# A change to a kernel

A Trainium2 kernel in raw Bass. Each change is traced through the code before it is run; then its result is given, and at the end why.

## The inputs

From the reference program:

~~~python
D_MODEL = 1024
BATCH = 1
SEQ = 512
DEPTH = 4
N_MIXERS = 3
N_A_LAYERS = (DEPTH + 2) // 3
N_B_LAYERS = (DEPTH + 1) // 3
N_C_LAYERS = DEPTH // 3
NORM_EPS = 1e-6
NEG_BIG = -1e30
LB_FLOOR = 1e-30
A_WIDTH = D_MODEL
A_HEAD_DIM = 128
A_HEADS = A_WIDTH // A_HEAD_DIM
A_CHUNK = 64
B_HEAD_DIM = 64
B_HEADS = D_MODEL // B_HEAD_DIM
B_WIDTH = B_HEADS * B_HEAD_DIM
DILATED_GROUPS = ((128, 1), (512, 4), (2048, 16))
B_N_GROUPS = len(DILATED_GROUPS)
ALIBI_MAX_EXP = 8.0
C_WIDTH = D_MODEL
C_CHUNK = 128
C_GROUPS = 8
C_GROUP_DIM = C_WIDTH // C_GROUPS
kernel_name = 'hybrid_hgrn2_dilated_gmlp'
_drawn_inputs = setup_inputs
def setup_inputs(seed: int = 0) -> dict:
    key = jax.random.key(seed)
    ks = jax.random.split(key, 16)
    nrm = jax.random.normal
    f32 = jnp.float32
    return {
        'x': nrm(ks[0], (BATCH, SEQ, D_MODEL), f32),
        'norm_w': 1.0 + 0.02 * nrm(ks[1], (DEPTH, D_MODEL), f32),
        'a_w_in': nrm(ks[2], (N_A_LAYERS, D_MODEL, 4 * A_WIDTH), f32) * D_MODEL ** -0.5,
        'a_lower_bounds': 0.1 * nrm(ks[3], (N_A_LAYERS, A_WIDTH), f32),
        'a_o_norm_w': 1.0 + 0.02 * nrm(ks[4], (N_A_LAYERS, A_HEAD_DIM), f32),
        'a_w_out': nrm(ks[5], (N_A_LAYERS, A_WIDTH, D_MODEL), f32) * A_WIDTH ** -0.5,
        'b_w_in': nrm(ks[6], (N_B_LAYERS, D_MODEL, (3 * B_N_GROUPS + 1) * B_WIDTH), f32) * D_MODEL ** -0.5,
        'b_q_norm_w': 1.0 + 0.02 * nrm(ks[7], (N_B_LAYERS, B_N_GROUPS, B_HEAD_DIM), f32),
        'b_k_norm_w': 1.0 + 0.02 * nrm(ks[8], (N_B_LAYERS, B_N_GROUPS, B_HEAD_DIM), f32),
        'b_w_out': nrm(ks[9], (N_B_LAYERS, B_WIDTH, D_MODEL), f32) * B_WIDTH ** -0.5,
        'c_w_in': nrm(ks[10], (N_C_LAYERS, D_MODEL, 3 * C_WIDTH), f32) * D_MODEL ** -0.5,
        'c_v_norm_w': 1.0 + 0.02 * nrm(ks[11], (N_C_LAYERS, C_WIDTH), f32),
        'c_v_norm_b': 0.02 * nrm(ks[12], (N_C_LAYERS, C_WIDTH), f32),
        'c_w_s': nrm(ks[13], (N_C_LAYERS, C_GROUPS, C_CHUNK, C_CHUNK), f32) * C_CHUNK ** -0.5,
        'c_b_s': 1.0 + 0.1 * nrm(ks[14], (N_C_LAYERS, C_GROUPS, C_CHUNK), f32),
        'c_w_out': nrm(ks[15], (N_C_LAYERS, C_WIDTH, D_MODEL), f32) * C_WIDTH ** -0.5,
    }
def setup_inputs(seed=0):
    import zlib
    import numpy as np
    out = dict(_drawn_inputs(seed))
    spreads = {}
    factors = {'a_lower_bounds': 8.0,
     'a_o_norm_w': 3.845,
     'b_q_norm_w': 8.0,
     'b_k_norm_w': 8.0,
     'c_v_norm_w': 8.0,
     'c_v_norm_b': 8.0}
    for name, (base, spread) in spreads.items():
        noise = np.random.default_rng([zlib.crc32(name.encode()), seed]).standard_normal(out[name].shape)
        drawn = base * np.exp(spread * noise) if base else spread * noise
        out[name] = __import__('jax').numpy.asarray(drawn.astype(out[name].dtype))
    for name, factor in factors.items():
        out[name] = (out[name] * factor).astype(out[name].dtype)
    return out
~~~

## The kernel

This version passes the check below. Parts that the changes do not touch are left out, as marked.

~~~python
from contextlib import ExitStack
import numpy as np
import concourse.bass as bass
from concourse import mybir
F32 = mybir.dt.float32
F32R = mybir.dt.float32r
U8 = mybir.dt.uint8
ALU = mybir.AluOpType
ACT = mybir.ActivationFunctionType
AX = mybir.AxisListType.X
P = 128
D = 1024
S = 512
KT = D // P
TT = S // P
HEADS = D // P
EPS = 1e-6
LB_FLOOR = 1e-30
RAW = 4
HALF = 3
SLOTS = 2 * HALF + 1
# ... lines 22 to 27 stand in the diff
SMALL_CONSTANTS = 8
GELU_SCALE = 2 * (2 / np.pi) ** 0.5
MASKED = -3e38
DIL = (1, 4, 16)
WINDOW = (128, 512, 2048)
B_UNITS = 12
B_STEPS = 8
LAYER_IN = (HEADS * A_CHUNKS, HEADS * B_CHUNKS, C_V_CHUNKS + C_UG_CHUNKS, HEADS * A_CHUNKS)
IN0 = [sum(LAYER_IN[:n]) + OUT_CHUNKS * n for n in range(4)]
OUT0 = [IN0[n] + LAYER_IN[n] for n in range(4)]
ACC_OF = (HEADS * A_CHUNKS, HEADS * (B_UNITS + 1), 4 * TT + C_UG_CHUNKS, HEADS * A_CHUNKS)
ACC0 = [sum(ACC_OF[:n]) for n in range(4)]
def a_ring(par, c):
    return c // 2 * HALF + c % 2
def b_half(par, g):
    return (par + g) % 2
def b_ring(par, c):
# ... lines 45 to 50 left out
def pair_ring(c):
    return c // 2 % 2 * HALF + c % 2
def shape_constants():
    ident = np.eye(P, dtype=np.float32)
# ... lines 55 to 65 left out
        at = P * TT + n * 64 * TT
# ... lines 67 to 80 left out
def build(nc, x, norm_w, a_w_in, a_lower_bounds, a_o_norm_w, a_w_out, b_w_in, b_q_norm_w, b_k_norm_w,
# ... lines 82 to 88 left out
    with ctx:
        xt = sb("xt", [P, TT, D])
        op_hi = sb("op_hi", [P, KT, S], F32R)
        op_lo = sb("op_lo", [P, KT, S], F32R)
        y = sb("y", [P, KT, S])
        raw = sb("raw", [P, RAW, KT, P])
        w_hi = sb("w_hi", [P, SLOTS, KT, P], F32R)
        w_lo = sb("w_lo", [P, SLOTS, KT, P], F32R)
        xn = y[:, 0:4].rearrange("p (a b) c -> p a (b c)", a=2)
        norm_b = y[:, 4:6].rearrange("p b c -> p (b c)")
        ident = sb("ident", [P, P])
        perm = sb("perm", [P, P])
        stat = sb("stat", [P, 16])
        eps = sb("eps", [P, 1])
# ... lines 103 to 115 left out
        at = 0
        a_q, at = carve(at, 2, S)
        a_k, at = carve(at, 2, S)
        a_t, at = carve(at, 2, 2 * S)
        a_v, at = carve(at, 2, S)
        a_gate, at = carve(at, 2, S)
        a_sig, at = carve(at, 3, S)
        a_vt, at = carve(at, TT, P)
        a_sd, at = carve(at, TT, P)
        a_sx, at = carve(at, 6, P)
        a_sq, at = carve(at, TT, P)
        a_on, at = carve(at, TT, P)
        a_ss, at = carve(at, 3, TT)
        mask_f, at = carve(at, TT * P + LEVELS * TT * 64)
        a_mask = sb("a_mask", [P, TT * P + LEVELS * TT * 64], U8)
        at = 0
        b_raw, at = carve(at, B_UNITS, 256)
        b_qk, at = carve(at, 6, S)
        b_v, at = carve(at, 2, B_UNITS, P)
        b_gate, at = carve(at, 2, S)
        b_eg, at = carve(at, S)
        b_sq, at = carve(at, 256)
        b_s, at = carve(at, 2, 768)
        b_pt, at = carve(at, 2, 768)
        b_dist, at = carve(at, TT * S + 256)
        b_o, at = carve(at, TT, P)
        b_ss, at = carve(at, B_UNITS * 4)
        b_rs, at = carve(at, B_UNITS * 4)
        b_small, at = carve(at, 4, 2)
        slope = sb("slope", [P, 48])
        at = 0
        c_v, at = carve(at, TT, D)
        c_vw, at = carve(at, D)
        c_vb, at = carve(at, D)
        c_ws, at = carve(at, HEADS, P)
        c_wt, at = carve(at, HEADS, P)
        c_bs, at = carve(at, HEADS, P)
        c_x2, at = carve(at, 2, S)
        c_z, at = carve(at, 2, S)
        c_u, at = carve(at, 2, S)
        c_g, at = carve(at, 2, S)
        c_st, at = carve(at, TT, 12)
        c_mv, at = carve(at, TT, 4)
        causal, at = carve(at, P)
        ones = sb("ones", [1, P])
        ps = [ctx.enter_context(nc.psum_tensor(f"ps{n}", [P, S], F32)) for n in range(8)]
        acc = ps[0:2]
        score = ps[2:4]
        turn = ps[4:6]
        obank = ps[6]
        spare = ps[7]
        s_ident = sem("s_ident")
# ... lines 168 to 170 left out
        s_x = [sem(f"s_x{t}") for t in range(TT)]
        s_normw = sem("s_normw")
        raw_landed = [sem(f"raw_landed{n}") for n in range(RAW)]
        hi_done = sem("hi_done")
        lo_done = sem("lo_done")
# ... lines 176 to 179 left out
        rstd_done = sem("rstd_done")
        sd_zero = sem("sd_zero")
        s_set = sem("s_set")
        ssq_done = sem("ssq_done")
        ms_done = sem("ms_done")
        root_done = sem("root_done")
        xn_done = sem("xn_done")
        xT_done = sem("xT_done")
        h_hi = sem("h_hi")
        h_lo = sem("h_lo")
        x_new = sem("x_new")
        out_ready = sem("out_ready")
        y_done = sem("y_done")
        y_hi = sem("y_hi")
        y_lo = sem("y_lo")
        acc_ready = sem("acc_ready")
# ... lines 196 to 240 left out
        cw_masked = sem("cw_masked")
        cwT_ready = sem("cwT_ready")
        cwT_done = sem("cwT_done")
# ... lines 244 to 246 left out
        gelu_done = sem("gelu_done")
# ... lines 248 to 265 left out
        def static(v):
            return isinstance(v, int)
# ... lines 268 to 279 left out
            return ((a[0], b[0]), (a[1], b[0]), (a[0], b[1]))
        def h_part(buf, n, t, half):
            ks = slice(half * 4, half * 4 + 4)
# ... lines 283 to 292 stand in the diff
                if static(n):
                    if n >= RAW:
                        sp.wait_ge(lo_done, n - (RAW - 1))
                    sp.dma_start(raw[:, slot], src).then_inc(raw_landed[slot], 16)
                else:
                    split = sp.to_reg(n - (RAW - 1))
                    sp.dma_start(raw[:, slot], src).wait_op(lo_done, split, "sem-ge").then_inc(raw_landed[slot], 16)
            def load_columns(n0, w, cols):
                for c, col in enumerate(cols):
                    load((n0 + c) % RAW, columns(w, col), n0 + c)
# ... lines 303 to 316 left out
            for n in range(layers):
                w_out = (a_w_out, b_w_out, c_w_out, a_w_out)[n][n // 3]
# ... lines 319 to 327 left out
                if n == 2:
                    sp.wait_ge(y_done, 2 * KT)
                    sp.dma_start(causal, c_causal).then_inc(s_cvec, 16)
                    sp.dma_start(c_ws, c_w_s[0].rearrange("g t s -> t g s")).then_inc(s_cvec, 16)
                    sp.dma_start(c_vw, c_v_norm_w[0:1, :].to_broadcast([P, D])).then_inc(s_cvec, 16)
                    sp.dma_start(c_vb, c_v_norm_b[0:1, :].to_broadcast([P, D])).then_inc(s_cvec, 16)
                    sp.dma_start(c_bs[0:1], c_b_s[0:1]).then_inc(s_cvec, 16)
# ... lines 335 to 343 stand in the diff
        def _(pool):
            pool.dma_start(ident[:], c_ident).then_inc(s_ident, 16)
            pool.dma_start(vec_rows[0:16, :], a_lower_bounds.rearrange("l (h p) -> (l h) p", p=P)).then_inc(s_const, 16)
# ... lines 347 to 353 left out
            def split_lo(slot, ring, n):
                pool.wait_ge(hi_done, n + 1)
                nc.gpsimd.tensor_tensor(w_lo[:, ring], raw[:, slot], w_hi[:, ring].bitcast(F32),
                                        ALU.subtract).then_inc(lo_done, 1)
# ... lines 358 to 363 left out
            for n in range(layers):
                if n % 3 == 0:
                    split_layer(n, len(A_PARTS), a_ring)
                elif n == 1:
                    split_layer(n, len(B_PARTS), b_ring)
                else:
# ... lines 370 to 419 stand in the diff
                    i = j * 2 + par
                    h = i + (H0 - 1)
                    prev = 1 - par
                    later = not static(h) or h > H0
# ... lines 424 to 431 left out
                    def scores(g):
                        q, k, bank = a_q[:, prev], a_k[:, prev], score[g % 2]
# ... lines 434 to 482 left out
                    def bank_free(c):
                        first = static(i) and i == 0
# ... lines 485 to 492 left out
                    steps = {}
                    if mix:
                        steps[1] = [turn_v]
                        for g in range(G_STEPS):
                            steps.setdefault(int(2 + 2.4 * g), []).append(lambda g=g: scores(g))
# ... lines 498 to 506 stand in the diff
                            last = feature_step(acc[c % 2][:], a_ring(par, c), k)
                            if k == KT - 1:
                                last.then_inc(acc_ready, 1)
                        for step in steps.get(ks, ()):
                            step()
                iterations(pe, body)
            def layer_b(n):
                def body(j, par, proj, mix, end):
# ... lines 515 to 576 left out
                    steps = {}
                    if mix:
                        for b in range(6):
                            steps[2 + 2 * b] = [lambda b=b: turn_qk(b)]
                        for s in range(B_STEPS + 2):
# ... lines 582 to 591 stand in the diff
                        if proj:
                            bank = acc[(par + v) % 2]
                            if k == 0:
                                if v in (0, 4, 5, 9):
                                    upto = {0: 3, 4: 4, 5: 7, 9: 10}[v]
                                    pe.wait_ge(lo_done, chunk(IN0[n], len(B_PARTS), j, par, upto))
                                bank_free(v)
                            if v == 4:
# ... lines 600 to 616 stand in the diff
                    if g >= 2:
                        pe.wait_ge(y_done, KT * n + g - 1)
                    for t in range(TT):
                        tile = score[g % 2][:, t * P:(t + 1) * P]
                        nc.tensor.matmul(tile, c_v[:, t, g * P:(g + 1) * P], c_wt[:, g], start=True, stop=False)
                        last = nc.tensor.matmul(tile, ones[0:1, :], c_bs[0:1, g], start=False, stop=True)
                    last.then_inc(sp_ready, 1)
# ... lines 624 to 636 stand in the diff
                        if c == 0:
                            pe.wait_ge(gelu_done, 15 if p == 4 else 12 + p)
                        if c == 1 and p > 4:
                            pe.wait_ge(cgate_done, p - 4)
                        if c == 1 and p == 4:
                            pe.wait_ge(gelu_done, 16)
                        for k in range(KT):
                            last = feature_step(acc[c][:], pair_ring(2 * p + c), k)
                        last.then_inc(acc_ready, 1)
                    if p >= 7:
# ... lines 647 to 654 stand in the diff
                    layer_b(n)
                else:
# ... lines 657 to 659 left out
        def _(act):
            def split_hi(slot, landed_at, ring, n):
                act.wait_ge(raw_landed[slot], landed_at)
                nc.scalar.activation(w_hi[:, ring], raw[:, slot], ACT.Copy).then_inc(hi_done, 1)
            def split_chunks(n0, per, j, par, chunks, ring):
                for c in chunks:
                    slot, at = landed(n0, per, j, par, c)
                    split_hi(slot, at, ring(par, c), None)
# ... lines 668 to 722 stand in the diff
                    i = j * 2 + par
                    h = i + (H0 - 1)
                    later = not static(h) or h > H0
                    if mix:
                        act.wait_ge(acc_ready, i * 4 + A0)
                        if not static(h) or h > 0:
                            act.wait_ge(gate_done, h)
                        nc.scalar.activation(a_sig[:, 1], acc[1][:], ACT.Sigmoid).then_inc(g_act, 1)
                        act.wait_ge(vT_ready, h + 1)
                        if later:
# ... lines 733 to 742 stand in the diff
                        act.wait_ge(acc_ready, i * 4 + (A0 + 1))
                        if not (static(i) and i < 2):
                            act.wait_ge(g_ready, i * G_STEPS + G_STEPS * (H0 - 1))
# ... lines 746 to 748 left out
                        nc.scalar.activation(a_sig[:, 2], acc[0][:], ACT.Sigmoid, scale=-1.0).then_inc(f_act, 1)
                        act.wait_ge(acc_ready, i * 4 + (A0 + 2))
# ... lines 751 to 780 left out
            def layer_b(n):
                B0, per = ACC0[n], len(B_PARTS)
                def body(j, par, proj, mix, end):
# ... lines 784 to 787 left out
                    def qk_out(b):
# ... lines 789 to 793 left out
                        nc.scalar.activation(b_qk[:, b], turn[b % 2][:], ACT.Copy,
                                             scale=vec[:, col:col + 1]).then_inc(qkT_done, 1)
                    def exps(a):
# ... lines 797 to 799 left out
                        nc.scalar.activation(b_s[:, a % 2], b_s[:, a % 2], ACT.Exp, bias=b_small[:, 0, a % 2:a % 2 + 1],
                                             accum_out=b_small[:, 1, a % 2:a % 2 + 1]).then_inc(e_done, 1)
# ... lines 802 to 806 left out
                    def unit(v):
                        u = b_unit(v)
                        bank = acc[(par + v) % 2]
# ... lines 810 to 821 left out
                    def roots():
# ... lines 823 to 825 left out
                        nc.scalar.activation(b_rs, b_ss, ACT.Sqrt, scale=1.0 / 64, bias=eps[:]).then_inc(broot_done, 1)
                    def chunks(cs, sem_, value):
                        if value is not None:
                            act.wait_ge(sem_, value)
                        split_chunks(IN0[n], per, j, par, cs, b_ring)
# ... lines 831 to 847 stand in the diff
                            plan.append((8 * v + 8, gate if v == 4 else lambda v=v: unit(v)))
                        plan.append((104.5, roots))
                    if mix:
                        for b in range(6):
                            plan.append((3 + 2 * b, lambda b=b: qk_out(b)))
# ... lines 853 to 868 stand in the diff
                    nc.scalar.activation(c_x2[:, u % 2, 0:width], bank, ACT.Square).then_inc(sqc_done, 1)
                    act.wait_ge(z_done, u + 1)
                    nc.scalar.activation(c_z[:, u % 2, 0:width], c_z[:, u % 2, 0:width], ACT.Sigmoid,
                                         scale=GELU_SCALE).then_inc(sig_done, 1)
                for p in range(LAYER_IN[n] // 2):
# ... lines 874 to 892 stand in the diff
                                nc.scalar.activation(c_mv[:, t, 2:3], c_mv[:, t, 1:2], ACT.Sqrt,
                                                     bias=eps[:]).then_inc(croot_done, 1)
                        continue
                    g = p - 4
                    act.wait_ge(acc_ready, C0 + 16 + 2 * g + 1)
                    gelu(16 + g, acc[0][:], S)
                    act.wait_ge(acc_ready, C0 + 16 + 2 * g + 2)
# ... lines 900 to 905 stand in the diff
            for n in range(layers):
                if n:
                    norm(n)
                if n % 3 == 0:
                    layer_a(n, n // 3)
                elif n == 1:
# ... lines 912 to 953 stand in the diff
                    steps[0] += 1
                    ins.then_inc(bound_step, 1)
                    dve.wait_ge(bound_step, steps[0])
                dve.wait_ge(s_vecT, 1)
                nc.vector.tensor_copy(vec[:], spare[:, 0:24]).then_inc(vec_step, 1)
# ... lines 959 to 976 left out
            def layer_a(n, idx):
# ... lines 978 to 983 left out
                def body(j, par, proj, mix, end):
# ... lines 985 to 1027 left out
                    def keep(g):
# ... lines 1029 to 1031 left out
                        else:
# ... lines 1033 to 1035 left out
                            of = score[g % 2][:, 0:256].rearrange("p (b m) -> p b m", m=m)
# ... lines 1037 to 1049 left out
                    def into_y():
                        dve.wait_ge(oT_ready, h)
                        nc.vector.scalar_tensor_tensor(y[:, i - 2], turn[1][:], vec[:, 16 + idx:17 + idx],
                                                       a_gate[:, par], ALU.mult, ALU.mult).then_inc(y_done, 1)
                    if mix:
                        gate()
                    for g in range(8):
# ... lines 1057 to 1062 stand in the diff
                            forget()
                        if g == 6 and proj:
                            query()
# ... lines 1066 to 1071 left out
            def layer_b(n):
                B0 = ACC0[n]
                dve.wait_ge(s_dist, 16)
                def body(j, par, proj, mix, end):
# ... lines 1076 to 1079 left out
                    def unit(v):
                        u = b_unit(v)
                        bank = acc[(par + v) % 2]
# ... lines 1083 to 1143 left out
                    plan = []
# ... lines 1145 to 1147 left out
                    if mix:
                        plan.append((0, norm_qk))
                        for a in range(B_STEPS):
                            plan.append((16 + 9 * a + 2, lambda a=a: bias(a)))
# ... lines 1152 to 1157 stand in the diff
            def layer_c(n):
                dve.wait_ge(s_cvec, 80)
                nc.vector.tensor_tensor(c_ws, c_ws, causal.unsqueeze(1).to_broadcast([P, HEADS, P]),
                                        ALU.mult).then_inc(cw_masked, 1)
# ... lines 1162 to 1199 left out
                for g in range(HEADS):
                    gelu(16 + g, acc[0][:], S, y[:, g])
                    dve.wait_ge(cg_act, g + 1)
                    nc.vector.tensor_tensor(c_g[:, 1], c_g[:, 0], acc[1][:], ALU.mult).then_inc(cgate_done, 1)
                    dve.wait_ge(cgate_done, g + 1)
                    nc.vector.tensor_tensor(y[:, g], y[:, g], c_g[:, 1], ALU.mult).then_inc(cug_done, 1)
                    dve.wait_ge(cug_done, g + 1)
                    layer_norm(((0, 1), (2, 3))[g] if g < 2 else ())
# ... lines 1208 to 1229 stand in the diff
def kernel(**inputs):
    import concourse.bacc as bacc
    from concourse.bass_utils import run_bass_kernel_spmd
# ... lines 1233 to 1241 left out
~~~

## The check

Each version is built for the chip and then run in the instruction-level simulator with its race detector on. The run must end, and the outputs must be finite and agree with the reference within bounds. A version can fail by a data race, a semaphore race, a deadlock, NaN or inf, wrong values, a read of memory that it has not written, or a refusal by the build. The simulator fills memory that was never written with NaN and refuses most reads of bytes that still belong to an earlier tile.

## Change 1, to the kernel above

~~~diff
--- before.py
+++ after.py
@@ -22,6 +22,12 @@
 A_PARTS = (1, 0, 2, 3)
 B_PARTS = (0, 1, 2, 9, 3, 4, 5, 6, 7, 8)
 A_CHUNKS, B_CHUNKS, OUT_CHUNKS = len(A_PARTS), len(B_PARTS), 8
+OUT_RING = (0, 1, 3, 4, 2, 5, 6, 4)
+OUT_COLUMNS = (0, 1, 2, 3, 4, 5, 7, 6)
+WIDE = 4
+NARROW = ((0, 0), (0, 1), (1, 0), (1, 1), (0, 2), (1, 2), (0, 3), (1, 3))
+OUT_UNITS = WIDE + len(NARROW)
+FINAL = tuple(WIDE + 1 + NARROW.index((1, t)) for t in range(4))
 C_V_CHUNKS, C_UG_CHUNKS = 8, 16
 LEVELS = 7
 G_STEPS = LEVELS + 3
@@ -283,10 +289,19 @@
             if n == 1:
                 return buf[:, ks].rearrange("p k (r a) -> p k r a", a=32)[:, :, :, 8 * t:8 * t + 8]
             return buf[:, ks, t * P:(t + 1) * P]
-        def turned_part(n, half):
+        def turned_part(n, t, half):
+            bank = h_banks(n, t)[half][:]
             if n == 1:
-                return turn[half][:].rearrange("p (k r a) -> p k r a", k=4, a=8)
-            return turn[half][:].rearrange("p (k c) -> p k c", k=4)
+                return bank.rearrange("p (k r a) -> p k r a", k=4, a=8)
+            return bank.rearrange("p (k c) -> p k c", k=4)
+        def h_banks(n, t):
+            if t == 1:
+                return score
+            if t == 2:
+                return (obank, spare)
+            return acc if t == 3 and n == 1 else turn
+        def wide_bank(n, t):
+            return acc[t] if t < 2 else ((obank, spare) if n == 2 else score)[t - 2]
         @block.sync
         def _(sp):
             def load(slot, src, n):
@@ -335,9 +350,9 @@
                     load_columns(IN0[n], c_w_in[0], [D + c * P for c in range(C_V_CHUNKS)])
                     load_columns(IN0[n] + C_V_CHUNKS, c_w_in[0],
                                  [part * D + g * P for g in range(HEADS) for part in (0, 2)])
-                load_columns(OUT0[n], w_out, [c * P for c in range(OUT_CHUNKS)])
+                load_columns(OUT0[n], w_out, [c * P for c in OUT_COLUMNS])
             for t in range(TT):
-                sp.wait_ge(x_new, (layers - 1) * 16 + 12 + t + 1)
+                sp.wait_ge(x_new, (layers - 1) * OUT_UNITS + FINAL[t])
                 sp.dma_start(out[0, t * P:(t + 1) * P, :], xt[:, t]).then_inc(s_out, 16)
             sp.wait_ge(s_out, 16 * TT)
         @block.gpsimd
@@ -370,50 +385,86 @@
                     for c in range(LAYER_IN[n]):
                         split_lo((IN0[n] + c) % RAW, pair_ring(c), IN0[n] + c)
                 for c in range(OUT_CHUNKS):
-                    split_lo((OUT0[n] + c) % RAW, pair_ring(c), OUT0[n] + c)
+                    split_lo((OUT0[n] + c) % RAW, OUT_RING[c], OUT0[n] + c)
         @block.tensor
         def _(pe):
-            def feature_step(bank, ring, k):
+            def feature_step(bank, ring, k, tokens=slice(0, S)):
                 w = (w_hi[:, ring, k, :], w_lo[:, ring, k, :])
-                h = (op_hi[:, k, :], op_lo[:, k, :])
+                h = (op_hi[:, k, tokens], op_lo[:, k, tokens])
                 for p, (a, b) in enumerate(terms(w, h)):
                     last = nc.tensor.matmul(bank, a, b, start=(k == 0 and p == 0), stop=(k == KT - 1 and p == 2))
                 return last
-            def token_step(bank, ring, size, k, t):
-                w = (w_hi[:, ring:ring + size, k, :], w_lo[:, ring:ring + size, k, :])
+            def token_step(bank, slots, k, t):
+                if isinstance(slots, slice):
+                    w = (w_hi[:, slots, k, :], w_lo[:, slots, k, :])
+                else:
+                    w = tuple(half[:, 0:2 * HALF].rearrange("p (h s) k c -> p h s k c", h=2)[:, :, 0:2, k, :]
+                              for half in (w_hi, w_lo))
                 h = (op_hi[:, k, t * P:(t + 1) * P], op_lo[:, k, t * P:(t + 1) * P])
                 for p, (a, b) in enumerate(terms(h, w)):
                     last = nc.tensor.matmul(bank, a, b, start=(k == 0 and p == 0), stop=(k == KT - 1 and p == 2))
                 return last
-            def transpose_x(n):
+            def transpose_x(n, t):
+                if n == 0 and t == 0:
+                    pe.wait_ge(s_ident, 16)
                 turned = perm if n == 1 else ident
+                for half in range(2):
+                    pe.wait_ge(xn_done, 8 * n + 2 * t + half + 1)
+                    bank = h_banks(n, t)[half]
+                    if t == 3 and n != 1:
+                        pe.wait_ge(h_lo, 8 * n + 1 + half)
+                    for k in range(4):
+                        kk = half * 4 + k
+                        last = nc.tensor.transpose(bank[:, k * P:(k + 1) * P],
+                                                   xn[:, t % 2, kk * P:(kk + 1) * P], turned[:])
+                    last.then_inc(xT_done, 1)
+            def wide(n, k, tiles):
+                pe.wait_ge(y_lo, KT * n + k + 1)
+                if k == 0:
+                    pe.wait_ge(lo_done, OUT0[n] + 4)
+                for t in tiles:
+                    last = token_step(wide_bank(n, t)[:], None, k, t)
+                    if k == KT - 1:
+                        last.then_inc(out_ready, 1)
+            def output_projection(n):
+                wide(n, KT - 1, range(TT))
+                for u, (b, t) in enumerate(NARROW, WIDE):
+                    if t == 0:
+                        pe.wait_ge(lo_done, OUT0[n] + 6 + 2 * b)
+                    pe.wait_ge(x_new, OUT_UNITS * n + (u - WIDE + 1 if u < WIDE + 2 else u - 1))
+                    for k in range(KT):
+                        last = token_step(acc[u % 2][:, 0:256], (slice(2, 6, 3), slice(4, 7, 2))[b], k, t)
+                    last.then_inc(out_ready, 1)
+                    if n + 1 < layers and u in (8, 9):
+                        transpose_x(n + 1, u - 8)
+            def lead_in(n):
+                transpose_x(n, 2)
+                if n % 3 == 0:
+                    pe.wait_ge(h_lo, 8 * n + 4)
+                    for c in range(2):
+                        pe.wait_ge(lo_done, IN0[n] + c + 1)
+                        for k in range(KT):
+                            feature_step(acc[c][:, 0:256], a_ring(0, c), k, slice(0, 256))
+                elif n == 2:
+                    for t in range(2):
+                        v_unit(n, 0, t)
+                transpose_x(n, 3)
                 if n == 0:
-                    pe.wait_ge(s_ident, 16)
-                for t in range(TT):
-                    pe.wait_ge(xn_done, TT * n + t + 1)
-                    for half in range(2):
-                        if t:
-                            pe.wait_ge(h_lo, 8 * n + 2 * t - 1 + half)
-                        for k in range(4):
-                            kk = half * 4 + k
-                            last = nc.tensor.transpose(turn[half][:, k * P:(k + 1) * P],
-                                                       xn[:, t % 2, kk * P:(kk + 1) * P], turned[:])
-                        last.then_inc(xT_done, 1)
-                if n == 0:
+                    pe.wait_ge(h_lo, 6)
                     pe.wait_ge(s_const, 16 * SMALL_CONSTANTS)
                     nc.tensor.transpose(spare[:, 0:24], vec_rows[:], ident[0:24, 0:24]).then_inc(s_vecT, 1)
-                pe.wait_ge(h_lo, 8 * n + 8)
-            def output_projection(n):
-                pe.wait_ge(y_lo, KT * (n + 1))
-                for b in range(4):
-                    pe.wait_ge(lo_done, OUT0[n] + 2 * b + 2)
-                    for t in range(TT):
-                        u = 4 * b + t
-                        if u >= 2:
-                            pe.wait_ge(x_new, 16 * n + u - 1)
-                        for k in range(KT):
-                            last = token_step(acc[u % 2][:, 0:256], pair_ring(2 * b), 2, k, t)
-                        last.then_inc(out_ready, 1)
+                if n != 2:
+                    pe.wait_ge(h_lo, 8 * n + 8)
+            def v_unit(n, p, t):
+                u = 4 * p + t
+                if p == 0:
+                    pe.wait_ge(lo_done, IN0[n] + 2)
+                    pe.wait_ge(h_lo, 8 * n + 2 * t + 2)
+                if u >= 2:
+                    pe.wait_ge(gelu_done, u - 1)
+                for k in range(KT):
+                    last = token_step(acc[u % 2][:, 0:256], slice(p % 2 * HALF, p % 2 * HALF + 2), k, t)
+                last.then_inc(acc_ready, 1)
             def layer_a(n, idx):
                 H0 = HEADS * idx
                 def body(j, par, proj, mix, end):
@@ -498,9 +549,18 @@
                         steps[27] = [values]
                     if end:
                         steps.setdefault(3, []).append(turn_o)
+                    if mix and not proj:
+                        for g in range(3, G_STEPS):
+                            steps[int(2 + 2.4 * g)].append(lambda k=g - 3: wide(n, k, (0, 1)))
+                        for k in range(KT - 1):
+                            steps[27].append(lambda k=k: wide(n, k, (2, 3)))
                     for ks in range(len(A_PARTS) * KT):
                         c, k = divmod(ks, KT)
-                        if proj:
+                        if proj and static(i) and i == 0 and c < 2:
+                            last = feature_step(acc[c][:, 256:S], a_ring(par, c), k, slice(256, S))
+                            if k == KT - 1:
+                                last.then_inc(acc_ready, 1)
+                        elif proj:
                             if k == 0:
                                 pe.wait_ge(lo_done, chunk(IN0[n], len(A_PARTS), j, par, c) + 1)
                                 bank_free(c)
@@ -582,10 +642,17 @@
                             at = steps.setdefault(16 + 9 * s, [])
                             if s < B_STEPS:
                                 at.append(lambda a=s: scores(a))
+                            if not proj and 2 <= s < KT + 1:
+                                at.append(lambda k=s - 2: wide(n, k, (0, 1)))
                             if 1 <= s <= B_STEPS:
                                 at.append(lambda a=s - 1: turn_p(a))
+                            if not proj and s >= B_STEPS:
+                                for k in ((0, 1, 2), (3, 4))[s - B_STEPS]:
+                                    at.append(lambda k=k: wide(n, k, (2, 3)))
                             if s >= 2:
                                 at.append(lambda a=s - 2: values(a))
+                        if not proj:
+                            steps[99] = [lambda k=k: wide(n, k, (2, 3)) for k in (5, 6)]
                         steps[101] = [turn_o]
                     for ks in range((B_UNITS + 1) * KT):
                         v, k = divmod(ks, KT)
@@ -600,17 +667,20 @@
                                 last = feature_step(bank[:], SLOTS - 1, k)
                             else:
                                 g, t = divmod(b_unit(v), TT)
-                                last = token_step(bank[:, 0:3 * P], b_half(par, g) * HALF, 3, k, t)
+                                half = b_half(par, g) * HALF
+                                last = token_step(bank[:, 0:3 * P], slice(half, half + 3), k, t)
                             if k == KT - 1:
                                 last.then_inc(acc_ready, 1)
                         for step in steps.get(ks, ()):
                             step()
                 iterations(pe, body)
             def layer_c(n):
-                pe.wait_ge(cw_masked, 1)
-                for g in range(HEADS):
-                    last = nc.tensor.transpose(turn[g // 4][:, g % 4 * P:(g % 4 + 1) * P], c_ws[:, g], ident[:])
-                last.then_inc(cwT_ready, 1)
+                def turn_weights():
+                    pe.wait_ge(cw_masked, 1)
+                    pe.wait_ge(h_lo, 8 * n + 8)
+                    for g in range(HEADS):
+                        last = nc.tensor.transpose(turn[g // 4][:, g % 4 * P:(g % 4 + 1) * P], c_ws[:, g], ident[:])
+                    last.then_inc(cwT_ready, 1)
                 def spatial(g):
                     pe.wait_ge(ln_done, TT)
                     pe.wait_ge(cwT_done, 1)
@@ -624,13 +694,10 @@
                 for p in range(LAYER_IN[n] // 2):
                     if p < 4:
                         pe.wait_ge(lo_done, IN0[n] + 2 * p + 2)
-                        for t in range(TT):
-                            u = 4 * p + t
-                            if u >= 2:
-                                pe.wait_ge(gelu_done, u - 1)
-                            for k in range(KT):
-                                last = token_step(acc[u % 2][:, 0:256], pair_ring(2 * p), 2, k, t)
-                            last.then_inc(acc_ready, 1)
+                        for t in range(0 if p else 2, TT):
+                            v_unit(n, p, t)
+                            if p == 0 and t == 2:
+                                turn_weights()
                         continue
                     for c in range(2):
                         pe.wait_ge(lo_done, IN0[n] + 2 * p + c + 1)
@@ -647,8 +714,14 @@
                         spatial(p - 7)
                 for g in range(5, HEADS):
                     spatial(g)
+                for k in range(KT - 1):
+                    wide(n, k, (0, 1))
+                for k in range(KT - 1):
+                    wide(n, k, (2, 3))
+            for t in range(2):
+                transpose_x(0, t)
             for n in range(layers):
-                transpose_x(n)
+                lead_in(n)
                 if n % 3 == 0:
                     layer_a(n, n // 3)
                 elif n == 1:
@@ -668,55 +741,56 @@
             def split_pair(n0, p):
                 for c in (2 * p, 2 * p + 1):
                     split_hi((n0 + c) % RAW, 16 * ((n0 + c) // RAW + 1), pair_ring(c), None)
-            def split_first(n):
-                if n >= layers:
-                    return
-                if n:
-                    act.wait_ge(out_ready, 16 * (n - 1) + 12)
-                if n % 3 == 0:
-                    split_chunks(IN0[n], len(A_PARTS), 0, 0, (0, 1), a_ring)
-                elif n == 1:
-                    split_chunks(IN0[n], len(B_PARTS), 0, 0, (0, 1, 2), b_ring)
+            def split_out(n, chunks):
+                for c in chunks:
+                    at = OUT0[n] + c
+                    split_hi(at % RAW, 16 * (at // RAW + 1), OUT_RING[c], None)
+            def split_first(n, chunks):
+                for c in chunks:
+                    at = IN0[n] + c
+                    split_hi(at % RAW, 16 * (at // RAW + 1), c, None)
+            def square(n, t):
+                if n == 0:
+                    act.wait_ge(s_x[t], 16)
                 else:
-                    split_pair(IN0[n], 0)
+                    act.wait_ge(x_new, OUT_UNITS * (n - 1) + FINAL[t])
+                if t == 0 and n == 0:
+                    act.wait_ge(s_set, 1)
+                if TT * n + t >= 2:
+                    act.wait_ge(xT_done, 8 * n + 2 * t - 2)
+                nc.scalar.activation(xn[:, t % 2], xt[:, t], ACT.Square,
+                                     accum_out=stat[:, t:t + 1]).then_inc(ssq_done, 1)
+                act.wait_ge(ssq_done, TT * n + t + 1)
+                nc.scalar.activation(stat[:, 4 + t:5 + t], stat[:, t:t + 1], ACT.Sqrt, scale=1.0 / D,
+                                     bias=eps[:]).then_inc(root_done, 1)
             def norm(n):
+                early = n != 1
                 for t in range(TT):
-                    if n == 0:
-                        act.wait_ge(s_x[t], 16)
-                    else:
-                        act.wait_ge(x_new, 16 * (n - 1) + 12 + t + 1)
-                    if t == 0 and n == 0:
-                        act.wait_ge(s_set, 1)
-                    if TT * n + t >= 2:
-                        act.wait_ge(xT_done, 8 * n + 2 * t - 2)
-                    nc.scalar.activation(xn[:, t % 2], xt[:, t], ACT.Square,
-                                         accum_out=stat[:, t:t + 1]).then_inc(ssq_done, 1)
-                    act.wait_ge(ssq_done, TT * n + t + 1)
-                    nc.scalar.activation(stat[:, 4 + t:5 + t], stat[:, t:t + 1], ACT.Sqrt, scale=1.0 / D,
-                                         bias=eps[:]).then_inc(root_done, 1)
+                    square(n, t)
                     if n == 0 and t == 2:
-                        split_first(0)
-                    if t:
+                        split_first(0, (0, 1))
+                    if t and early:
                         h_hi_parts(n, t - 1)
-                h_hi_parts(n, TT - 1)
+                    if n == 1 and t == 2:
+                        act.wait_ge(out_ready, OUT_UNITS - 1)
+                        split_first(1, (2,))
+                for t in range(TT - 1 if early else 0, TT):
+                    h_hi_parts(n, t)
             def h_hi_parts(n, t):
                 if n == 1 and t == 0:
-                    act.wait_ge(out_ready, 16)
+                    act.wait_ge(out_ready, OUT_UNITS)
                 for half in range(2):
                     act.wait_ge(xT_done, 8 * n + 2 * t + half + 1)
-                    nc.scalar.activation(h_part(op_hi, n, t, half), turned_part(n, half),
+                    nc.scalar.activation(h_part(op_hi, n, t, half), turned_part(n, t, half),
                                          ACT.Copy).then_inc(h_hi, 1)
             def split_y(n, k):
                 act.wait_ge(y_done, KT * n + k + 1)
                 nc.scalar.activation(op_hi[:, k], y[:, k], ACT.Copy).then_inc(y_hi, 1)
             def output_chunks(n):
-                for p in range(1, 4):
-                    if p == 1:
-                        act.wait_ge(acc_ready, ACC0[n] + ACC_OF[n])
-                    else:
-                        act.wait_ge(out_ready, 16 * n + 4 * p - 4)
-                    split_pair(OUT0[n], p)
-                split_first(n + 1)
+                act.wait_ge(out_ready, OUT_UNITS * n + WIDE)
+                split_out(n, (7,))
+                if n + 1 < layers:
+                    split_first(n + 1, (0, 1))
             def layer_a(n, idx):
                 H0, A0, per = HEADS * idx, ACC0[n], len(A_PARTS)
                 def body(j, par, proj, mix, end):
@@ -733,10 +807,15 @@
                             act.wait_ge(o_ready, h)
                         nc.scalar.activation(a_vt, turn[0][:].rearrange("p (t c) -> p t c", t=TT),
                                              ACT.Copy).then_inc(vT_done, 1)
+                    if mix and not proj:
+                        split_out(n, (2, 3))
+                        for k in range(KT - 1):
+                            split_y(n, k)
+                        split_out(n, (4, 5, 6))
                     if proj:
                         if static(i) and i == 0:
                             if n:
-                                act.wait_ge(out_ready, 16 * n)
+                                act.wait_ge(out_ready, OUT_UNITS * n)
                         else:
                             act.wait_ge(acc_ready, i * 4 + A0)
                         split_chunks(IN0[n], per, j, par, (2, 3), a_ring)
@@ -831,17 +910,16 @@
                     def next_group0():
                         act.wait_ge(acc_ready, i * 13 + (B0 + 9))
                         if static(i) and i == HEADS - 1:
-                            split_pair(OUT0[n], 0)
+                            split_out(n, (0, 1))
                         else:
                             split_chunks(IN0[n], per, j if par == 0 else j + 1, 1 - par, (0, 1, 2), b_ring)
                     plan = []
                     if proj:
                         first = static(i) and i == 0
-                        plan.append((1, lambda: chunks((3,), acc_ready, None if first else i * 13 + B0)))
                         if first:
-                            plan.append((1.1, lambda: chunks((4, 5, 6), out_ready, 16)))
+                            plan.append((1, lambda: chunks((3, 4, 5, 6), out_ready, OUT_UNITS)))
                         else:
-                            plan.append((1.1, lambda: chunks((4, 5, 6), acc_ready, i * 13 + B0)))
+                            plan.append((1, lambda: chunks((3, 4, 5, 6), acc_ready, i * 13 + B0)))
                         plan.append((33, lambda: chunks((7, 8, 9), acc_ready, i * 13 + (B0 + 4))))
                         plan.append((73, next_group0))
                         for v in range(B_UNITS + 1):
@@ -853,16 +931,24 @@
                         for a in range(B_STEPS):
                             plan.append((16 + 9 * a + 4, lambda a=a: exps(a)))
                             plan.append((16 + 9 * a + 10.5, lambda a=a: p_out(a)))
+                    if mix and not proj:
+                        plan.append((14.5, lambda: act.wait_ge(acc_ready, B0 + ACC_OF[n])))
+                        plan.append((14.6, lambda: split_out(n, (2, 3))))
+                        for k in range(KT - 1):
+                            plan.append((16 + 9 * k + 6, lambda k=k: split_y(n, k)))
+                        for c in (4, 5, 6):
+                            plan.append((16 + 9 * c - 10, lambda c=c: split_out(n, (c,))))
                     for _, step in sorted(plan, key=lambda p: p[0]):
                         step()
                 iterations(act, body, peeled=1)
             def layer_c(n):
                 C0 = ACC0[n]
-                act.wait_ge(cwT_ready, 1)
-                for half in range(2):
-                    last = nc.scalar.activation(c_wt[:, half * 4:half * 4 + 4],
-                                                turn[half][:].rearrange("p (g c) -> p g c", g=4), ACT.Copy)
-                last.then_inc(cwT_done, 1)
+                def weights_out():
+                    act.wait_ge(cwT_ready, 1)
+                    for half in range(2):
+                        last = nc.scalar.activation(c_wt[:, half * 4:half * 4 + 4],
+                                                    turn[half][:].rearrange("p (g c) -> p g c", g=4), ACT.Copy)
+                    last.then_inc(cwT_done, 1)
                 def gelu(u, bank, width):
                     if u >= 2:
                         act.wait_ge(z_done, u - 1)
@@ -874,19 +960,21 @@
                     def next_pair():
                         before = C0 + (4 * p if p <= 4 else 16 + 2 * (p - 4))
                         if p == 0:
-                            act.wait_ge(out_ready, 16 * n)
+                            act.wait_ge(out_ready, OUT_UNITS * n)
                         else:
                             act.wait_ge(acc_ready, before)
                         if p + 1 < LAYER_IN[n] // 2:
                             split_pair(IN0[n], p + 1)
                         else:
-                            split_pair(OUT0[n], 0)
+                            split_out(n, (0, 1))
                     next_pair()
                     if p < 4:
                         for t in range(TT):
                             u = 4 * p + t
                             act.wait_ge(acc_ready, C0 + u + 1)
                             gelu(u, acc[u % 2][:, 0:256], 256)
+                            if u == 1:
+                                weights_out()
                         if p == 3:
                             for t in range(TT):
                                 act.wait_ge(cms_done, t + 1)
@@ -900,6 +988,12 @@
                     if g >= 1:
                         act.wait_ge(cgate_done, g)
                     nc.scalar.activation(c_g[:, 0], acc[1][:], ACT.Sigmoid).then_inc(cg_act, 1)
+                split_out(n, (2, 3))
+                for k in range(4):
+                    split_y(n, k)
+                split_out(n, (4, 5, 6))
+                for k in range(4, KT - 1):
+                    split_y(n, k)
             norm(0)
             act.wait_ge(bound_step, 1)
             nc.scalar.activation(bound[:, 2], bound[:, 2], ACT.Exp).then_inc(s_bact, 1)
@@ -912,42 +1006,55 @@
                     layer_b(n)
                 else:
                     layer_c(n)
-                for k in range(KT):
-                    if k == 0:
-                        act.wait_ge(acc_ready, ACC0[n] + ACC_OF[n])
-                    split_y(n, k)
+                split_y(n, KT - 1)
                 output_chunks(n)
         @block.vector
         def _(dve):
-            def norm(n):
+            def scale(n, t):
+                dve.wait_ge(root_done, TT * n + t + 1)
+                nc.vector.reciprocal(stat[:, 8 + t:9 + t], stat[:, 4 + t:5 + t]).then_inc(rstd_done, 1)
+                dve.wait_ge(rstd_done, TT * n + t + 1)
+                if t == 0:
+                    dve.wait_ge(s_normw, 16 * (n + 1))
+                for half in range(2):
+                    cols = slice(half * 512, (half + 1) * 512)
+                    nc.vector.scalar_tensor_tensor(xn[:, t % 2, cols], xt[:, t, cols], stat[:, 8 + t:9 + t],
+                                                   norm_b[:, cols], ALU.mult, ALU.mult).then_inc(xn_done, 1)
+            def first_norm():
                 for t in range(TT):
-                    dve.wait_ge(root_done, TT * n + t + 1)
-                    nc.vector.reciprocal(stat[:, 8 + t:9 + t], stat[:, 4 + t:5 + t]).then_inc(rstd_done, 1)
-                    dve.wait_ge(rstd_done, TT * n + t + 1)
-                    if t == 0:
-                        dve.wait_ge(s_normw, 16 * (n + 1))
-                    nc.vector.scalar_tensor_tensor(xn[:, t % 2], xt[:, t], stat[:, 8 + t:9 + t], norm_b,
-                                                   ALU.mult, ALU.mult).then_inc(xn_done, 1)
+                    scale(0, t)
                     if t:
-                        h_lo_parts(n, t - 1)
-                h_lo_parts(n, TT - 1)
+                        h_lo_parts(0, t - 1)
+                h_lo_parts(0, TT - 1)
             def h_lo_parts(n, t):
                 for half in range(2):
                     dve.wait_ge(h_hi, 8 * n + 2 * t + half + 1)
-                    nc.vector.tensor_tensor(h_part(op_lo, n, t, half), turned_part(n, half),
+                    nc.vector.tensor_tensor(h_part(op_lo, n, t, half), turned_part(n, t, half),
                                             h_part(op_hi, n, t, half).bitcast(F32), ALU.subtract).then_inc(h_lo, 1)
             def split_y(n, k):
                 dve.wait_ge(y_hi, KT * n + k + 1)
                 nc.vector.tensor_tensor(op_lo[:, k], y[:, k], op_hi[:, k].bitcast(F32),
                                         ALU.subtract).then_inc(y_lo, 1)
             def residual(n):
-                for b in range(4):
-                    cols = slice(b * 256, (b + 1) * 256)
-                    for t in range(TT):
-                        u = 4 * b + t
-                        dve.wait_ge(out_ready, 16 * n + u + 1)
-                        nc.vector.tensor_tensor(xt[:, t, cols], xt[:, t, cols], acc[u % 2][:, 0:256],
-                                                ALU.add).then_inc(x_new, 1)
+                def add(u):
+                    if u < WIDE:
+                        t, cols, of = u, slice(0, 512), wide_bank(n, u)[:]
+                    else:
+                        b, t = NARROW[u - WIDE]
+                        cols, of = slice(512 + b * 256, 768 + b * 256), acc[u % 2][:, 0:256]
+                    dve.wait_ge(out_ready, OUT_UNITS * n + u + 1)
+                    nc.vector.tensor_tensor(xt[:, t, cols], xt[:, t, cols], of, ALU.add).then_inc(x_new, 1)
+                early = n > 0
+                for u in range(OUT_UNITS):
+                    add(u)
+                    if n + 1 < layers and u in (7, 8, 9, 11):
+                        t = (7, 8, 9, 11).index(u)
+                        scale(n + 1, t)
+                        if t and early:
+                            h_lo_parts(n + 1, t - 1)
+                if n + 1 < layers:
+                    for t in range(TT - 1 if early else 0, TT):
+                        h_lo_parts(n + 1, t)
             def bounds():
                 steps = [0]
                 def step(ins):
@@ -1057,6 +1164,8 @@
                         if mix:
                             move_on(g)
                             keep(g)
+                        if mix and not proj and g:
+                            split_y(n, g - 1)
                         if g == 0 and end:
                             into_y()
                         if g == 3 and proj:
@@ -1152,6 +1261,9 @@
                             plan.append((16 + 9 * a + 10.4, lambda a=a: p_out(a)))
                             plan.append((16 + 9 * a + 19, lambda a=a: o_out(a)))
                         plan.append((103.5, into_y))
+                    if mix and not proj:
+                        for k in range(KT - 1):
+                            plan.append((16 + 9 * k + 11.5, lambda k=k: split_y(n, k)))
                     for _, step in sorted(plan, key=lambda p: p[0]):
                         step()
                 iterations(dve, body)
@@ -1208,22 +1320,24 @@
                     if g >= 3:
                         gated(g - 3)
                 for g in range(5, HEADS):
+                    split_y(n, 2 * g - 10)
+                    if g < HEADS - 1:
+                        split_y(n, 2 * g - 9)
                     gated(g)
+                for k in (5, 6):
+                    split_y(n, k)
             nc.vector.memset(ones[:], 1.0)
             nc.vector.memset(eps[:], EPS).then_inc(s_set, 1)
-            norm(0)
+            first_norm()
             bounds()
             for n in range(layers):
-                if n:
-                    norm(n)
                 if n % 3 == 0:
                     layer_a(n, n // 3)
                 elif n == 1:
                     layer_b(n)
                 else:
                     layer_c(n)
-                for k in range(KT):
-                    split_y(n, k)
+                split_y(n, KT - 1)
                 residual(n)
 _INPUTS = ("x", "norm_w", "a_w_in", "a_lower_bounds", "a_o_norm_w", "a_w_out", "b_w_in", "b_q_norm_w",
            "b_k_norm_w", "b_w_out", "c_w_in", "c_v_norm_w", "c_v_norm_b", "c_w_s", "c_b_s", "c_w_out")
~~~

### Trace

1. Hunks in order.
- Constants: output ring slots, column order, 4 wide units plus 8 narrow ones, `FINAL`.
- `h_banks`/`wide_bank`: choose PSUM banks per token tile.
- SP: `OUT_COLUMNS` order; final waits use `FINAL`.
- Pool: output chunks go to `OUT_RING`.
- PE: token slices in `feature_step`, strided slots in `token_step`, per-tile `transpose_x`, new `wide`, `output_projection`, `lead_in`, `v_unit`; wide steps hung into the ends of layers a, b and c; `turn_weights` moved.
- ACT: `split_out`, `split_first`, `square`, `norm`, earlier `split_y`, `weights_out`.
- DVE: `scale` in halves, `first_norm`, `residual` with the next layer's norm inside, earlier `split_y`.

2. Slots and columns. Chunks 0..3 sit in slots 0, 1, 3, 4 with columns 0..3. The wide view `0:2 * HALF` as (2, 3), `[:, :, 0:2, k, :]`, gives 0, 1, 3, 4: 512 columns, one bank. Narrow b=0 takes `slice(2, 6, 3)` = 2, 5, holding chunks 4, 5 (columns 4, 5). b=1 takes 4, 6, holding chunk 7 (column 6) and chunk 6 (column 7). `lo_done` 4, 6 and 8 cover them. Chunk 7 replaces chunk 3 in slot 4; `act.wait_ge(out_ready, OUT_UNITS * n + WIDE)` guards that, and Pool follows `hi_done`. Consistent.

3. `FINAL`. `NARROW` indexes of (1,0), (1,1), (1,2), (1,3) are 2, 3, 5, 7, so `FINAL` = 7, 8, 10, 12. Adds u=6, 7, 9, 11 finish tiles 0..3; DVE runs `scale` after u=7, 8, 9, 11. None is early.

4. Does early `split_y` overwrite `op_hi` still in use? Layer a's last mixing pass has i=8 and ACT first waits `i * 4 + A0`, which is all 32 units. Layer b waits `B0 + ACC_OF[n]`. Layer c has waited for `C0 + 32` in its last gelu. Heads 0..6 are in `y` by then: in layer a at i=8 `into_y` writes `y[:, 6]` at g==0, before `split_y(n, 6)` at g=7. Closed.

5. Wide into `acc` at layer a's end. PE waits `y_lo` for k=0, which DVE gives at g=1, after `gate()`; its `y_hi` comes after ACT's Sigmoid of `acc[1]`. The waits tie both readers to the new write. The score banks come after `values`, whose waits are among the left-out lines.

6. Narrow rotation inside a layer. u=4 waits `x_new` 1 (add 0 out of `acc[0]`), u=5 waits 2, u=6 waits 5 (add 4), u=11 waits 10 (add 9). Every reuse of `acc` within the projection is covered. Tile 1's transpose into `score` follows u=9, which waited for 8 adds, so adds 2 and 3 are past.

7. Does the early `h_hi` overwrite tokens still being projected? Tile 0 is read by u=4 and 6, tile 1 by u=5 and 7. `transpose_x(n + 1, 0)` is issued after u=8, and `h_hi` waits `xT_done`. The Trainium skill states that matmuls complete in program order, so those reads are past. For n=1 the permuted layout is held until `out_ready` 12.

8. Deadlock around u=7..9. Add 7 needs only u=7; `square(n, 0)` needs `x_new` 7, `square(n, 1)` needs 8; `scale` then feeds the transposes after u=8 and u=9. `square(n, 2)` needs add 9 and `xT_done` for tile 0, both available. `h_lo` for tile 1 needs the transposes after u=9, which need only `xn_done` of tile 1. No cycle.

9. Partial feature step. `lead_in` writes `acc[c][:, 0:256]`, and the body later starts a second group on columns 256:512 of the same bank. The skill's PSUM page says `first_mm` clears the bits of the whole bank and not the data; the first group is already complete, so its sums stay. Values hold.

10. Who frees `acc` for `lead_in`? Narrow u=10 is in `acc[0]` and u=11 in `acc[1]`, read by `add(10)` and `add(11)`. DVE's order from u=9 with n=1 or 2 is: `add(9)`, `scale(n + 1, 2)`, `h_lo_parts(n + 1, 1)`, `add(10)`, `add(11)`, `scale(n + 1, 3)`.

Take the step from layer 1 to layer 2. PE runs u=10, u=11 (having waited for `x_new` 12+10, that is add 9), then `transpose_x(2, 2)`, waiting up to `xn_done` 16+6. That is `scale(2, 2)`, before `add(10)`. Then `v_unit(2, 0, 0)` has `u >= 2` false and waits only `lo_done, IN0[n] + 2` and `h_lo, 8 * n + 2`, then starts into `acc[0][:, 0:256]`. `h_lo` 18 is tile 0, given before `add(9)`. So which wait covers `add(10)`?

11. `lo_done` as a hidden cover: ACT issues `split_first(n + 1, (0, 1))` in `output_chunks`, after `out_ready` +4 and before the norm, and Pool follows; neither waits for adds 10 or 11. `v_unit(2, 0, 1)` waits `h_lo` 8n+4, tile 1, again before `add(10)`, yet overwrites `acc[1]`, which `add(11)` reads. `xn_done` 8n+7, the first signal after `add(11)`, is awaited by `transpose_x(n, 3)`, which comes after both units. No wait remains: PE's writes of `acc[0]`/`acc[1]` and DVE's reads are unordered.

12. The same hole at layer 2 to 3: `pe.wait_ge(h_lo, 8 * n + 4)` and `lo_done` precede `feature_step(acc[c][:, 0:256], ...)`, with adds 10 and 11 of layer 2 possibly pending. From layer 0 to 1 it is absent: the only use of `acc` in `lead_in(1)` is `transpose_x(1, 3)`, whose `xn_done` follows `add(11)`. Layer 0's first entry has no earlier adds.

13. Would values break? During u=11 and the transposes DVE usually reaches `add(10)`, so numbers may come out right; the order is still missing. A same-bank PE write with a VectorE read is also a collision by the PSUM page.

14. Remaining places. Slot 2 for layer 1's chunk 2 waits `out_ready` 11, after u=10, the last reader of slots 2 and 5. For n=0, `spare` is reused after `h_lo` 6. Layer c: `turn_weights` waits `h_lo` 8n+8 before reusing `turn`; `weights_out` after u=1 matches it. The end of layer c: DVE's splits 0..6 interleave with `gated` without a cycle, since `split_y(n, 4)` follows `gated(4)` and 5 and 6 come last.

15. Weighing: the arithmetic, ring slots and waits otherwise agree. The one fault met is the missing order between the last two residual adds and the first projection of layers 2 and 3 into `acc`, present whatever the timing. The race detector is expected to report it at the start of layer 2.

Verdict before the run: it fails with a data race (chance of passing: 8 in 100).

### Result

The version failed with a data race.

~~~text
PsumBankConflict: PSUM bank conflict (core 0): PE WRITE(ps0) and the earlier DVE READ(ps0) both use PSUM bank 0, partitions 0-31, and nothing orders them: the earlier instruction is DVE instruction #1134 and engine PE is only synchronized with DVE instructions through #1131.
Prior Instruction I-10999 : DVE TensorTensor wait:S[out_ready]>=23 out=[dt.float32@xt_set+3584:[[4096, 128], [1, 256]]] in=[dt.float32@xt_set+3584:[[4096, 128], [1, 256]], dt.float32@ps0_set:[[512, 128], [1, 256]]] op=AluOpType.add  update:S[x_new]++1
Current Instruction I-4952 :  PE Matmult wait:S[h_lo]>=18 out=[dt.float32@ps0_set:[[512, 128], [1, 256]]] in=[dt.float32r@w_hi_set:[[7168, 128], [1024, 2], [1, 128]], dt.float32r@op_hi_set:[[4096, 128], [1, 128]]] start_tensor_calc=True stop_tensor_calc=False tile_size=(128, 128) tile_position=(0, 0) 
~~~

## Trying a fix

Steps 10 to 12 found this fault. DVE #1134, waiting `out_ready` 23 (12 + 11), is layer 1's `add(10)` on `ps0`; PE, waiting `h_lo` 18, is `v_unit(2, 0, 0)`, synchronized only through #1131. PE must see both last adds before reusing `acc`, likewise at layer 3.

~~~diff
--- before.py
+++ after.py
@@ -440,4 +440,6 @@
             def lead_in(n):
                 transpose_x(n, 2)
+                if n:
+                    pe.wait_ge(x_new, OUT_UNITS * n)
                 if n % 3 == 0:
                     pe.wait_ge(h_lo, 8 * n + 4)
~~~

`x_new` at `OUT_UNITS * n` means all twelve adds of the previous layer are finished, so both `acc` banks are free for layers 2 and 3. No cycle arises: `add(10)` and `add(11)` need only projections and tile 1 transposes that PE issued earlier, and `scale(n, 2)` was already awaited. Layer 1 gains a harmless wait. The remaining risk is a second fault in layer 2 or 3, hidden until now, partly behind left-out lines. Chance of passing: 80 in 100.

The patched version passed the check.

The pass confirms that no race is left that the detector reports; the patched version was not run on a chip. The patch cures the fault with slightly more order than needed: unit 0 uses `acc[0]` and needs only `add(10)`, yet waits for `add(11)` too. Layer 1's wait is redundant before `transpose_x(1, 3)`. Layer 3's share was not tested alone.

## Why change 1 failed

The rule is that of the Trainium skill's PSUM page: two engines on one bank and quadrant need an order between them, reads included. Before the change, `norm(n)` ran after the whole of `residual`, and `transpose_x` ended with `pe.wait_ge(h_lo, 8 * n + 8)`, which covered every add. On a chip an overlap raises `PSUM_COLLISION`, and an early write could replace the sum before it is added (not run).

The trace in hindsight. The forecast before the run was right, by the true cause. Steps 10 and 11 decided it, with the exact bank, add and wait.

Step 4 is wrong for layer c where it says that heads 0..6 are in `y` by then. ACT's wait for `C0 + 32` stands after its last `gelu`, not in it, and DVE runs `gated(5)` and `gated(6)` only in its closing loop. What protects those heads is `act.wait_ge(y_done, KT * n + k + 1)` in `split_y`; the conclusion on `op_hi` stands, since the wait for `C0 + 32` still comes before the splits.

Step 11 has one false phrase: `xn_done` 8n+7 is not "the first signal after `add(11)`". `add(11)` itself raises `x_new`, and the reciprocal's `rstd_done` also comes before it. The conclusion stands, since PE awaits neither of them there.

Step 12's second hole, into layer 3, is real by the code. The patched version closes it with the same wait, which stands in `lead_in` ahead of both branches. Step 13's "usually reaches" is a guess that no run shows.

Step 5 rests partly on left-out lines for the last readers of `acc` and `score`. The pass of the patched version, which leaves those lines alone, settles that doubt for the checker, as it does the deadlock question of step 8.

To carry over. When a next stage's first PSUM writes are moved ahead of the wait that closed the previous stage, list the last reads of each reused bank and find a wait that covers them. A guard such as `u >= 2` puts no wait on the first uses, so some other wait, there or earlier on the same engine, must cover the previous stage, as `h_lo` did before the change.
